# A change to a kernel

A Trainium2 kernel in raw Bass. Each change is traced through the code before it is run; then its result is given, and at the end why.

## The inputs

From the reference program:

~~~python
D_MODEL = 1024
BATCH = 1
SEQ = 128
DEPTH = 1
DEC_BATCH = 1
DEC_SEQ = 2048
PAST_LEN = 128
GRID_W = 64
D_MIX = D_MODEL
D_ATT = D_MIX // 2
D_CONV = D_MIX - D_ATT
HEAD_DIM = 64
V_DIM = 2 * HEAD_DIM
N_ATT_HEADS = D_ATT // V_DIM
CONV_W = 3
ROPE_FREQS = HEAD_DIM // 4
ROPE_BASE = 10000.0
Q_BLOCK = 128
EPS = 1e-6
SPLITS = (D_ATT, D_ATT, D_ATT, D_ATT, D_CONV, D_CONV, D_CONV, D_CONV)
D_IN = sum(SPLITS)
kernel_name = "hymba_diffattn_shortconv_dit_step"
_drawn_inputs = setup_inputs
def setup_inputs(seed: int = 0) -> dict:
    key = jax.random.key(seed)
    ks = jax.random.split(key, 20)
    f = jnp.float32
    nrm = lambda k, s, sc: jax.random.normal(k, s, f) * sc
    return {
        "x_prompt": nrm(ks[0], (BATCH, SEQ, D_MODEL), 1.0),
        "x_sample": nrm(ks[1], (DEC_BATCH, DEC_SEQ, D_MODEL), 1.0),
        "cache_k": nrm(ks[2], (DEC_BATCH, DEPTH, PAST_LEN, N_ATT_HEADS, 2, HEAD_DIM), 1.0),
        "cache_v": nrm(ks[3], (DEC_BATCH, DEPTH, PAST_LEN, N_ATT_HEADS, V_DIM), 1.0),
        "c": nrm(ks[4], (DEC_BATCH, D_MODEL), 1.0),
        "c_ctx": nrm(ks[5], (D_MODEL,), 1.0),
        "norm_w": 1.0 + nrm(ks[6], (DEPTH, D_MODEL), 0.02),
        "w_ada": nrm(ks[7], (DEPTH, D_MODEL, 3 * D_MODEL), 0.5 * D_MODEL ** -0.5),
        "b_ada": nrm(ks[8], (DEPTH, 3 * D_MODEL), 0.02),
        "w_in": nrm(ks[9], (DEPTH, D_MODEL, D_IN), D_MODEL ** -0.5),
        "q_norm_w": 1.0 + nrm(ks[10], (DEPTH, HEAD_DIM), 0.02),
        "k_norm_w": 1.0 + nrm(ks[11], (DEPTH, HEAD_DIM), 0.02),
        "lambda_q1": nrm(ks[12], (DEPTH, HEAD_DIM), 0.1),
        "lambda_k1": nrm(ks[13], (DEPTH, HEAD_DIM), 0.1),
        "lambda_q2": nrm(ks[14], (DEPTH, HEAD_DIM), 0.1),
        "lambda_k2": nrm(ks[15], (DEPTH, HEAD_DIM), 0.1),
        "subln_w": 1.0 + nrm(ks[16], (DEPTH, V_DIM), 0.02),
        "conv_w": nrm(ks[17], (DEPTH, CONV_W, D_CONV), CONV_W ** -0.5),
        "conv_b": nrm(ks[18], (DEPTH, D_CONV), 0.02),
        "w_out": nrm(ks[19], (DEPTH, D_MIX, D_MODEL), D_MIX ** -0.5),
    }
def setup_inputs(seed=0):
    import zlib
    import numpy as np
    out = dict(_drawn_inputs(seed))
    spreads = {}
    factors = {'cache_k': 8.0,
     'cache_v': 8.0,
     'norm_w': 2.843,
     'q_norm_w': 8.0,
     'k_norm_w': 2.739,
     'lambda_q1': 8.0,
     'lambda_k1': 4.597,
     'lambda_q2': 64.0,
     'lambda_k2': 8.0,
     'subln_w': 64.0,
     'conv_b': 26.682}
    for name, (base, spread) in spreads.items():
        noise = np.random.default_rng([zlib.crc32(name.encode()), seed]).standard_normal(out[name].shape)
        drawn = base * np.exp(spread * noise) if base else spread * noise
        out[name] = __import__('jax').numpy.asarray(drawn.astype(out[name].dtype))
    for name, factor in factors.items():
        out[name] = (out[name] * factor).astype(out[name].dtype)
    return out
~~~

## The kernel

This version passes the check below. Parts that the changes do not touch are left out, as marked.

~~~python
import math
from contextlib import ExitStack
import numpy as np
import concourse.bass as bass
from concourse import mybir
F32 = mybir.dt.float32
F32R = mybir.dt.float32r
ALU = mybir.AluOpType
ACT = mybir.ActivationFunctionType
AX = mybir.AxisListType
P = 128
D = 1024
DJ = D // P
SAMPLE, PROMPT, CACHE = 2048, 128, 128
T = SAMPLE + PROMPT
KEYS = SAMPLE + CACHE
KCOLS = KEYS + PROMPT
H = 4
HD = 64
N = 512
NG = -(-T // N)
GW = -(-T // (NG * 64)) * 64
GROUPS = [(g * GW, min(GW, T - g * GW)) for g in range(NG)]
# ... lines 24 to 26 left out
XGROUPS = [(g * XG, XG) for g in range(SAMPLE // XG)] + [(SAMPLE, PROMPT)]
KT = KEYS // P
TILES = T // P
EPS = 1e-6
LAM_INIT = 0.8 - 0.6 * math.exp(-0.3 * 0)
BANKS = 5
# ... lines 33 to 35 left out
QT = SAMPLE // P
NORM_AT = {2: 0, 4: 1, 5: 2, 6: 3}
ITS = H * QT // 4
TGROUPS = [(0, 4), (4, 4), (8, 4), (12, 4), (16, 1)]
PIECES = [(0, 1024), (1024, SAMPLE), (SAMPLE, KEYS)]
S_COMB, S_TR, S_PV, S_OUT = 2, 3, 5, 7
NT = H * QT
def wait(eng, sem, value):
    if isinstance(value, int) and value <= 0:
        return
# ... lines 46 to 52 stand in the diff
    with ctx:
        def sb(name, shape, dt=F32, c=ctx):
            return c.enter_context(nc.sbuf_tensor(name, shape, dt))
        def sem(name):
            return ctx.enter_context(nc.semaphore(name))
        ps = ctx.enter_context(nc.psum_tensor("ps", [P, 8, N], F32))
# ... lines 59 to 65 left out
        sc = sb("sc", [P, DJ, 2])
# ... lines 67 to 90 left out
        with ExitStack() as bctx:
            kb = sb("kb", [P, 2, 2, KEYS], F32R, bctx)
            qb = sb("qb", [P, 4, 2, 2, P], F32R, bctx)
# ... lines 94 to 110 stand in the diff
            sb("pad0", [P, 2 * KEYS - 2 * DJ * P - H * N], F32, cctx)
            wo = sb("wo", [P, DJ, 2, DJ, P], F32R, cctx)
# ... lines 113 to 120 left out
        xs = scr[:, 0:4096].rearrange("p (b j t) -> p b j t", b=2, j=DJ)
        xsq = scr[:, 4096:6144].rearrange("p (j t) -> p j t", j=DJ)
# ... lines 123 to 128 stand in the diff
        sig = scr[:, 0:2 * N].rearrange("p (b n) -> p b n", b=2)
        gs, ccs, cc_, chi, clo = (scr[:, i * N:(i + 1) * N] for i in range(2, 7))
# ... lines 131 to 133 left out
        gcb = scr[:, g0:g0 + T]
        def useq(tg):
            c0, n = GROUPS[tg]
            return [(ub, c0, slice(0, n))] if tg < TG else [(ub, c0, slice(0, SPLIT)), (up, 0, slice(SPLIT, n))]
# ... lines 138 to 143 left out
        s_raw2 = [sem(f"s_raw2{i}") for i in range(2)]
# ... lines 145 to 150 stand in the diff
        lam_e = sem("lam_e")
# ... lines 152 to 155 left out
        sum_mm = sem("sum_mm")
# ... lines 157 to 164 left out
        z_mm = sem("z_mm")
        z_used = sem("z_used")
        hi_ready = sem("hi_ready")
# ... lines 168 to 174 stand in the diff
        zr_ready = sem("zr_ready")
        sig_ready = sem("sig_ready")
        cvc = sem("cvc")
        tapped = sem("tapped")
        s_p = sem("s_p")
        s_k = sem("s_k")
        s_v = [sem(f"s_v{i}") for i in range(2)]
        s_q = [sem(f"s_q{i}") for i in range(4)]
        pr_mm = sem("pr_mm")
        pr_v = sem("pr_v")
        pr_a = sem("pr_a")
# ... lines 186 to 200 left out
        e0_done = sem("e0_done")
# ... lines 202 to 209 stand in the diff
        c_raw = [sem(f"c_raw{i}") for i in range(2)]
# ... lines 211 to 227 left out
        V_UNITS = TILES
# ... lines 229 to 231 left out
        XN = len(XGROUPS)
# ... lines 233 to 236 left out
        def f32(ap):
            return ap.bitcast(F32)
        def r32(ap):
            return ap.bitcast(F32R)
        def v_tiles(g):
            return range(max(0, 2 * g - 3), 2 * g - 1) if g < XN else range(2 * g - 3, TILES)
        def trbank(g):
            cnt = TGROUPS[g][1]
            return ps[:, 5 + g % 2, 0:cnt * P] if g < 4 else ps[:, 4, 2 * P:(2 + cnt) * P]
        @block.sync
        def _(sp):
# ... lines 248 to 252 left out
            def load_ada(hf):
                wait(sp, mod_mm, hf - 1)
# ... lines 255 to 257 left out
            sp.dma_start(vraw.rearrange("p (h t) -> p h t", h=H),
                         a["cache_k"].rearrange("h p t -> p h t")).then_inc(s_craw, 16)
            load_ada(1)
            sp.dma_start(xs[:, 0], a["xT"][:, :, 0:XG]).then_inc(s_x[0], 16)
            sp.wait_ge(hi_ready, 1)
            sp.wait_ge(lo_ready, 1)
# ... lines 264 to 276 stand in the diff
            load_w(1, 1)
# ... lines 278 to 284 left out
            for g in range(1, XN + 1):
                if g + 1 < XN:
# ... lines 287 to 292 left out
                if g == XN:
                    sp.wait_ge(hlo_ready, XN)
# ... lines 295 to 307 stand in the diff
                    if u == 2:
# ... lines 309 to 314 left out
                    if u == NG - 1:
                        sp.dma_start(a["new_k"][h], qt1[u % 2][:, SPLIT:n]).then_inc(aux_stored, 16)
                    sp.wait_ge(q_lo, QK_UNITS * h + u + 1)
                    dst = spill["k"] if u < NG else spill["q"]
                    for hl, src in ((0, qhi), (1, qlo)):
                        sp.dma_start(dst[h, hl, :, c0:c0 + n], src[u % 2][:, 0:n]).then_inc(q_stored[u % 2], 16)
            def load_q(t, head, col):
                for ver in range(2):
                    for hl in range(2):
                        half = HD * (hl ^ ver)
                        sp.dma_start(f32(qb[half:half + HD, t, ver]),
                                     spill["q"][head, hl, :, col:col + P].rearrange("(m d) t -> d m t", m=2))\
                            .then_inc(s_q[t], 16)
            def load_k(head):
                for hl in range(2):
                    for k0, k1, c0 in ((0, SAMPLE, 0), (SAMPLE, KEYS, T)):
                        sp.dma_start(f32(kb[HD * hl:HD * hl + HD, head % 2, :, k0:k1]),
# ... lines 332 to 339 stand in the diff
                        for ver in range(2):
                            half = HD * (hl ^ ver)
                            sp.dma_start(f32(qp[half:half + HD, ver, 2 * head:2 * head + 2]),
                                         spill["q"][head, hl, :, SAMPLE:T].rearrange("(m d) t -> d m t", m=2))\
                                .then_inc(s_p, 16)
# ... lines 345 to 351 stand in the diff
                for hl, src in ((0, chi), (1, clo)):
                    sp.dma_start(spill["cv"][f, hl, :, c0:c0 + n], src[:, 0:n]).then_inc(stored, 16)
            for f in range(H):
                c = CVC + CV * f
                for tg in range(NG):
# ... lines 357 to 366 left out
                    sp.wait_ge(z_used, CV0 + CV_UNITS * f + CV * tg + 1)
                    sp.dma_start(spill["ga"][f, :, c0:c0 + n], gs[:, 0:n]).then_inc(aux_stored, 16)
                    if tg == TG and f + 1 < H:
                        sp.wait_ge(w_lo, c + 6)
                        load_w(c + 7, 0)
# ... lines 372 to 379 stand in the diff
            store_conv(H - 1, TG - 1)
            load_q(1, 0, P)
            load_q(2, 0, 2 * P)
            store_conv(H - 1, TG)
# ... lines 384 to 390 stand in the diff
                wait(sp, c_wlo, n - 1)
                sp.dma_start(worw[:, n % 2], a["w_out"][n]).then_inc(c_raw[n % 2], 16)
            for it in range(ITS):
                head = it // 4
                for t in range(4):
# ... lines 396 to 401 left out
                    if it % 4 == 0 and head > 0 and t == 3:
                        sp.wait_ge(pv_mm, 4 * it - 1)
                        load_v(head, 0)
                    if it % 4 == 1 and head > 0 and t == 0:
                        sp.wait_ge(pv_mm, 4 * (it - 1))
# ... lines 407 to 459 left out
        def _(pool):
# ... lines 461 to 463 left out
            def qk_unit(h, u, unit=True, lo=True):
                k = QK_UNITS * h + u
                b = u % 2
                if unit:
                    n = GROUPS[u % NG][1]
                    t1, t2 = qt1[b][:, 0:n], qt2[b][:, 0:n]
                    cols = slice(GROUPS[u % NG][0], GROUPS[u % NG][0] + n)
# ... lines 471 to 522 left out
        def _(pe):
            def sums(k, n, lhsT, parts, bank):
                pe.wait_ge(sq_ready, k + 1)
                wait(pe, std_ready, k - 1)
                for j, part in enumerate(parts):
                    mm = pe.matmul(ps[:, bank, 0:n], lhsT, part, start=(j == 0), stop=(j == len(parts) - 1))
                mm.then_inc(sum_mm, 1)
            def passes(out, slot_of, rhs_of):
                todo = [(0, 0), (0, 1), (1, 0)]
                for i, (l, r) in enumerate(todo):
                    for j in range(DJ):
                        mm = pe.matmul(out, slot_of(l, j), rhs_of(r, j),
# ... lines 535 to 537 left out
            def mod_turn(hf):
                pe.wait_ge(mod_cp, hf + 1)
                for i in range(4 * hf, 4 * hf + 4):
                    mm = pe.transpose(ps[:, 7, 2 * i:2 * i + 2], modr[0:2, i * P:(i + 1) * P], ident[0:2, 0:2])
                mm.then_inc(mod_tr, 1)
            pe.wait_ge(sc_ready, 1)
            for hf in range(6):
                pe.wait_ge(s_wada[hf % 2], 16 * (hf // 2 + 1))
                wait(pe, mod_cp, hf - 4)
                for j in range(DJ):
                    mm = pe.matmul(ps[0:2, hf % BANKS, :], sc[:, j], wad[:, hf % 2, :, j, :],
# ... lines 549 to 586 left out
            with pe.Fori(0, H) as f:
                for tg in range(NG):
                    c0, n = GROUPS[tg]
                    for s in range(CV):
                        if tg == 0:
                            pe.wait_ge(w_lo, CVC + CV * f + s + 1)
                        pe.wait_ge(z_used, CV0 + CV_UNITS * f + CV * tg + s - 4)
                        passes(ps[:, (CV0 + s) % BANKS, 0:n], lambda l, j: w[:, CV_SLOT[s], l, j, :],
                               lambda r, j: hT[:, r, j, c0:c0 + n])
            def prompt_scores():
                pe.wait_ge(s_p, 16 * (6 * H + 1))
                pe.wait_ge(exp_done, 4 * NT)
                for m in range(2 * H):
                    for ver in range(2):
                        mm = pe.matmul(ps[:, m // 4, (m % 4) * P:(m % 4 + 1) * P], qp[:, ver, m], kp[:, m],
                                       start=(ver == 0), stop=(ver == 1))
                mm.then_inc(pr_mm, 1)
            def prompt_transposes():
                pe.wait_ge(pr_v, 7)
                for h in range(H):
# ... lines 607 to 635 stand in the diff
                for ver in range(2):
                    for c0 in range(k0, k1, N):
# ... lines 638 to 640 left out
                        mm = pe.matmul(out[:, c0 - k0:c1 - k0], qb[:, t, ver, m], keys, start=(ver == 0), stop=(ver == 1))
                return mm
            def step(it, t, sc=True, tr=True, tr_last=True, pv=True):
                n = 4 * it + t
                for p in range(4):
                    if sc:
                        if p == 0:
                            pe.wait_ge(s_q[t], 64 * (it + 1))
                            if t == 0:
                                pe.wait_ge(s_k, 64 * (it // 4 + 1))
                        wait(pe, exp_done, 4 * n + p - 1)
                        pair = ps[:, 2 * (p % 2):2 * (p % 2) + 2, :].rearrange("p c n -> p (c n)")
                        scores(it, t, pair, p // 2, *PIECES[p % 2]).then_inc(s_pair, 1)
                    if p == 0 and tr_last:
                        if sc or n == NT:
                            pe.wait_ge(expc_done, n)
                        transposes(n - 1 - S_TR, (t - 1 - S_TR) % 4, 4)
                    if pv:
# ... lines 659 to 676 stand in the diff
            for it in range(2):
                for t in range(4):
                    n = 4 * it + t
                    step(it, t, tr=n >= S_TR, tr_last=n > S_TR, pv=n >= S_PV)
            with pe.Fori(2, ITS) as it:
                for t in range(4):
                    step(it, t)
            prompt_scores()
            for n in range(NT, NT + S_PV):
# ... lines 686 to 690 left out
            def csums(k, n):
                pe.wait_ge(c_sq, k + 1)
                wait(pe, c_std, k - 1)
                pe.matmul(ps[:, 6 + k % 2, 0:n], ones, csq[:, k % 2, 0:n], start=True, stop=True).then_inc(c_sum, 1)
            def out_half(tg, o, half):
# ... lines 696 to 705 left out
                js = range(H) if half else range(H, DJ)
                for i, (l, r) in enumerate(((0, 0), (0, 1), (1, 0))):
                    for j in js:
                        mm = pe.matmul(ps[:, k % 4, 0:n], wo[:, o, l, j], mix[:, tg % 2, r, j, 0:n],
# ... lines 710 to 724 left out
        def _(act):
            act.wait_ge(s_const, 48)
            act.activation(sc[:].rearrange("p j v -> p (j v)"), c_in, ACT.Silu).then_inc(sc_ready, 1)
            act.wait_ge(lam_ch, 2)
            act.activation(lamt[:, 2:4], lamt[:, 0:2], ACT.Exp).then_inc(lam_e, 1)
            act.wait_ge(s_craw, 16)
            act.activation(r32(vhi), vraw, ACT.Copy).then_inc(hi_ready, 1)
            def w_split(c, buf, slot, ordinal):
                act.wait_ge(s_raw[buf], 16 * ordinal)
# ... lines 734 to 754 stand in the diff
                mod_copy(hf)
            def x_root(g):
                n = XGROUPS[g][1]
                act.wait_ge(sum_mm, g + 1)
                wait(act, rstd_ready, g)
                act.activation(xstd[:, 0:n], ps[:, 5 + g % 2, 0:n], ACT.Sqrt, scale=1.0 / D, bias=eps[:])\
# ... lines 761 to 766 left out
            for c in range(4):
                if c < 2:
                    w_split(c, c, c, 1)
                else:
                    act.wait_ge(s_raw2[c - 2], 16)
                    act.activation(w[:, c, 0], raw2[:, c - 2], ACT.Copy).then_inc(w_hi, 1)
            for g in range(XN):
                c0, n = XGROUPS[g]
                v = 0 if c0 < SAMPLE else 1
                tiles = list(v_tiles(g))
# ... lines 777 to 785 left out
                if 0 < g < XN - 1:
                    x_square(g + 1)
                for t in tiles[-1:]:
                    v_hi(t)
                if g + 1 < XN:
                    x_root(g + 1)
                if g == 1:
# ... lines 793 to 799 stand in the diff
                b = u % 2
                if sq:
                    n = GROUPS[u % NG][1]
                    act.wait_ge(z_mm, QK0 + k + 1)
                    act.wait_ge(sum_mm, XN + k - 1)
                    act.activation(qsq[b][:, 0:n], ps[:, (QK0 + u) % BANKS, 0:n], ACT.Square).then_inc(sq_ready, 1)
                if root:
                    n = GROUPS[(u - 1) % NG][1]
                    act.wait_ge(sum_mm, XN + k)
                    act.wait_ge(z_used, QK0 + k - 2)
                    act.activation(qrs[1 - b][:, 0:n], ps[:, 5 + (XN + u - 1) % 2, 0:n], ACT.Sqrt,
                                   scale=1.0 / HD, bias=eps[:]).then_inc(std_ready, 1)
                if u == 1 and sq:
                    act.wait_ge(z_mm, QK0 + QK_UNITS * h)
                    w_split(QKC + 2 * h + 1, 1, 0, 2 + h)
                if u == 6:
                    act.wait_ge(z_mm, QK0 + QK_UNITS * h + NG)
# ... lines 817 to 832 left out
            def conv(f, last):
# ... lines 834 to 836 left out
                for tg in range(NG):
                    n = GROUPS[tg][1]
                    for s in range(2):
                        act.wait_ge(z_mm, CV0 + CV_UNITS * f + CV * tg + s + 1)
                        act.wait_ge(z_used, CV0 + CV_UNITS * f + CV * (tg - 1) + s + 1)
                        act.activation(sig[:, s, 0:n], ps[:, (CV0 + s) % BANKS, 0:n], ACT.Sigmoid).then_inc(sig_ready, 1)
                if not last:
                    w_split(0, 0, CV_SLOT[0], 9 + 3 * f)
                    act.wait_ge(z_mm, CV0 + CV_UNITS * f + CV_UNITS - 3)
                    w_split(0, 1, CV_SLOT[1], 8 + 2 * f)
            conv(0, False)
            with act.Fori(1, H - 1) as f:
                conv(f, False)
            conv(H - 1, True)
            def prompt_exp():
                act.wait_ge(pr_v, 2)
# ... lines 853 to 859 stand in the diff
                act.wait_ge(pr_a, 3)
                act.dma_start(spill["att"][:, :, SAMPLE:T].rearrange("h p t -> p h t"),
                              pro[:].rearrange("p (h t) -> p h t", h=H)).then_inc(aux_stored, 16)
# ... lines 863 to 875 stand in the diff
                wait(act, att_stored[pb], 16 * (it - (2 if t == 1 else 1)))
                act.activation(atto[:, pb], ps[:, 7, pb * 2 * P:(pb + 1) * 2 * P], ACT.Copy).then_inc(att_evac, 1)
            def att_store(it, t):
# ... lines 879 to 882 left out
                if isinstance(it, int):
                    dst = spill["att"][u // 4, :, q0:q0 + 2 * P]
# ... lines 885 to 887 left out
            def step(it, t, sc=True, tr=True, tr_last=True, out=True):
                n = 4 * it + t
                b = t % 2
                for p in range(4):
                    m, c = p // 2, p % 2
                    if out and p == 0:
                        att_out(it, t)
                    if sc and p == 3:
                        act.wait_ge(mxc_done, n + 1)
                        wait(act, a_ready, 2 * (n - 1))
                        for mc in range(2):
                            dst = e0[:, t] if mc == 0 else e1[:, b]
                            em = act.activation(dst[:, SAMPLE:KEYS], ps[:, 4, mc * P:(mc + 1) * P], ACT.Exp,
                                                bias=stt[:, b, 0, 3 * mc + 2:3 * mc + 3],
                                                accum_out=stt[:, b, 1, 3 * mc + 2:3 * mc + 3])
                        em.then_inc(expc_done, 1)
                    if sc:
                        act.wait_ge(mx_done, 4 * n + p + 1)
                        if p == 0:
                            wait(act, t_mm, 5 * (n - 3))
                        if p == 2:
                            wait(act, a_ready, 2 * (n - 1) - 1)
                        if p == 3:
                            wait(act, a1_ready, n - 1)
                        dst = e0[:, t] if m == 0 else e1[:, b]
                        act.activation(dst[:, c * 1024:(c + 1) * 1024],
                                       ps[:, 2 * c:2 * c + 2, :].rearrange("p c n -> p (c n)"), ACT.Exp,
# ... lines 915 to 925 stand in the diff
            for it in range(3):
                for t in range(4):
                    n = 4 * it + t
                    step(it, t, tr=n >= S_TR, tr_last=n > S_TR, out=n >= S_OUT and t % 2 == 1)
            with act.Fori(3, ITS) as it:
                for t in range(4):
                    step(it, t, out=t % 2 == 1)
            for n in range(NT, NT + S_OUT - 1):
                step(n // 4, n % 4, sc=False, tr=n < NT + S_TR, tr_last=n <= NT + S_TR,
# ... lines 935 to 939 left out
                if n == NT + 2:
                    act.wait_ge(a_ready, 2 * NT)
                    act.wait_ge(a1_ready, NT)
# ... lines 943 to 979 left out
        def _(dve):
# ... lines 981 to 988 left out
            dve.tensor_tensor(lamt[:, 4:5], lamt[:, 3:4], lamt[:, 2:3], ALU.subtract).then_inc(lam_ch, 1)
            dve.wait_ge(lam_ch, 6)
            dve.tensor_scalar(lamc[:, 1:2], lamt[:, 4:5], -LAM_INIT, None, ALU.add).then_inc(lam_ch, 1)
            def cache_lo(i):
# ... lines 993 to 1005 stand in the diff
                wait(dve, xn_ready, g)
                dve.reciprocal(xrstd[:, 0:n], xstd[:, 0:n]).then_inc(rstd_ready, 1)
            dve.wait_ge(s_x[0], 16)
# ... lines 1009 to 1021 stand in the diff
                                      b_ada.rearrange("p (n o) -> p n o", o=1).to_broadcast([P, 24, 2]), ALU.add)\
# ... lines 1023 to 1031 left out
                c0 = XGROUPS[g][0]
                dve.tensor_copy(hT[:, 0, :, c0:c0 + n], x).then_inc(hhi_ready, 1)
# ... lines 1034 to 1051 stand in the diff
                comp = 1 - u // NG
                k = QK_UNITS * h + u
                b = u % 2
                rs, zn = qrs[b][:, 0:n], qzn[b][:, 0:n]
                dve.wait_ge(std_ready, XN + k + 1)
                dve.reciprocal(rs, rs).then_inc(rstd_ready, 1)
                dve.wait_ge(rstd_ready, XN + k + 1)
                wait(dve, p_t1, k)
                wait(dve, sh_ready, k - 1)
                dve.scalar_tensor_tensor(zn, ps[:, (QK0 + u) % BANKS, 0:n], qks[:, comp:comp + 1], rs,
                                         ALU.mult, ALU.mult).then_inc(z_used, 1)
                wait(dve, zr_ready, k)
                dve.wait_ge(z_used, QK0 + k + 1)
# ... lines 1065 to 1082 left out
            def conv_group(f, tg):
# ... lines 1084 to 1088 left out
                for i in range(3):
                    if i:
                        dve.wait_ge(cvc, base + i)
                    for seq, o, cols in useq(tg):
                        u = seq[:, o + i:o + i + cols.stop - cols.start]
                        if i == 0:
                            tap = dve.tensor_scalar(cc_[:, cols], u, wcol(0), wcol(3), ALU.mult, ALU.add)
                        else:
                            tap = dve.scalar_tensor_tensor(cc_[:, cols], u, wcol(i), cc_[:, cols], ALU.mult, ALU.add)
                    tap.then_inc(cvc, 1)
# ... lines 1099 to 1105 stand in the diff
            def conv(f, last):
                dve.wait_ge(cvc, 4 + 6 * NG * f)
# ... lines 1108 to 1110 left out
                for tg in range(NG):
# ... lines 1112 to 1115 left out
                    dve.wait_ge(aux_stored, 16 * (1 + H) + 16 * (NG * f + tg))
                    dve.tensor_tensor(gs[:, 0:n], z[0], sig[:, 0, 0:n], ALU.mult).then_inc(z_used, 1)
                    dve.wait_ge(sig_ready, 2 * (NG * f + tg) + 2)
                    g = gcb[:, c0:c0 + n]
                    dve.tensor_tensor(g, z[1], sig[:, 1, 0:n], ALU.mult).then_inc(z_used, 1)
                    dve.wait_ge(z_mm, z0 + 3)
                    dve.wait_ge(z_used, z0 + 2)
# ... lines 1123 to 1148 left out
            def prompt_maps():
                scores_p = maps(ps[:, 0:2, :].rearrange("p c n -> p (c n)"))
                dve.wait_ge(pr_mm, 1)
                dve.tensor_reduce(stp[:, 0], scores_p, AX.X, ALU.max).then_inc(pr_v, 1)
                dve.wait_ge(pr_v, 1)
                dve.tensor_tensor(maps(ep[:]), scores_p, wide(stp[:, 0]), ALU.subtract).then_inc(pr_v, 1)
                dve.wait_ge(pr_a, 1)
                dve.tensor_reduce(stp[:, 1], maps(ep[:]), AX.X, ALU.add).then_inc(pr_v, 1)
                dve.wait_ge(pr_v, 3)
                dve.reciprocal(stp[:, 2], stp[:, 1]).then_inc(pr_v, 1)
                dve.wait_ge(pr_v, 4)
                dve.tensor_tensor(stp[:, 3].rearrange("p (h m) -> p h m", m=2),
                                  stp[:, 2].rearrange("p (h m) -> p h m", m=2),
                                  lamc[:].rearrange("p (o m) -> p o m", o=1).to_broadcast([P, H, 2]), ALU.mult)\
                    .then_inc(pr_v, 1)
                dve.wait_ge(pr_v, 5)
                dve.tensor_tensor(maps(ep[:]), maps(ep[:]), wide(stp[:, 3]), ALU.mult).then_inc(pr_v, 1)
                dve.wait_ge(pr_v, 6)
# ... lines 1167 to 1185 stand in the diff
                dve.scalar_tensor_tensor(e0[:, t, k0:k1], e0[:, t, k0:k1], stt[:, t % 2, 7, c:c + 1],
                                         e1[:, t % 2, k0:k1], ALU.mult, ALU.add).then_inc(a_ready, 1)
            def bc(x):
# ... lines 1189 to 1195 stand in the diff
                    m, c = p // 2, p % 2
                    if sc:
                        dve.wait_ge(s_pair, 4 * n + p + 1)
                        if p == 0:
                            wait(dve, coef_done, n - 1)
                        dve.tensor_reduce(stt[:, b, 0, 3 * m + c:3 * m + c + 1],
                                          ps[:, 2 * c:2 * c + 2, :].rearrange("p c n -> p (c n)"), AX.X, ALU.max,
                                          negate=True).then_inc(mx_done, 1)
                    if p == 0 and comb:
                        combine(n - S_COMB, (t - S_COMB) % 4, 0)
                    if p == 0 and den:
                        dve.wait_ge(f_done, n)
# ... lines 1208 to 1225 stand in the diff
                        dve.tensor_reduce(stt[:, b, 5, 2:4], stt[:, b, 0, :].rearrange("p (m c) -> p m c", m=2), AX.X,
                                          ALU.min).then_inc(gm_done, 1)
                        dve.wait_ge(gm_done, n + 1)
                        dve.tensor_tensor(three(stt[:, b, 2, :]), bc(stt[:, b, 5, 2:4]), three(stt[:, b, 0, :]),
                                          ALU.subtract).then_inc(d_done, 1)
                    if p == 2 and comb:
                        combine(n - S_COMB, (t - S_COMB) % 4, 2)
                    if sc and p == 2:
# ... lines 1234 to 1246 stand in the diff
                    prompt_maps()
                if n == NT + 2:
# ... lines 1249 to 1255 stand in the diff
                n = GROUPS[tg][1]
# ... lines 1257 to 1294 left out
def _rope_tables():
# ... lines 1296 to 1303 left out
    for p in range(P):
        d = p % HD
        half, lower, i = d // 32, d % 32 < 16, d % 16
# ... lines 1307 to 1313 left out
def kernel(**inputs):
# ... lines 1315 to 1317 left out
    def cols(v):
# ... lines 1319 to 1328 left out
    small = np.concatenate([
        cols(x["norm_w"][0]), np.tile(x["q_norm_w"][0], 2)[:, None], np.tile(x["k_norm_w"][0], 2)[:, None],
# ... lines 1331 to 1352 left out
    for name, shape in (("y", [DJ, P, T]), ("new_k", [H, P, PROMPT]), ("new_v", [P, H * P])):
# ... lines 1354 to 1358 left out
    new_v = np.asarray(r["out_new_v"]).reshape(1, 1, PROMPT, H, P)
    return (np.ascontiguousarray(y[SAMPLE:])[None], np.ascontiguousarray(y[:SAMPLE])[None],
            np.ascontiguousarray(new_k), np.ascontiguousarray(new_v))
~~~

## The check

Each version is built for the chip and then run in the instruction-level simulator with its race detector on. The run must end, and the outputs must be finite and agree with the reference within bounds. A version can fail by a data race, a semaphore race, a deadlock, NaN or inf, wrong values, a read of memory that it has not written, or a refusal by the build. The simulator fills memory that was never written with NaN and refuses most reads of bytes that still belong to an earlier tile. The race detector takes semaphore waits and drains, with what follows from them, as order. Queue order serves between TensorE's matmuls and transposes, except in the row-tile case below; on another engine it does not order a compute instruction's write after an earlier compute instruction's read, whatever the distance. It also counts as data races, when nothing orders them, two engines on one PSUM bank and 32-partition quadrant, reads included; two matmuls from different row tiles of one tiling mode into one bank and quadrant; and two Pool instructions in which different Q7 cores both read or both write the same 16 partitions, the cores being counted from each operand's start partition. A wait on an engine's compute instruction covers its earlier compute instructions. Most reads of SBUF or PSUM bytes last written under another tensor's name are refused, padding included.

## Change 1, to the kernel above

~~~diff
--- before.py
+++ after.py
@@ -46,7 +46,7 @@
     eng.wait_ge(sem, value)
 def hymba_layer(nc, a):
     spill = {}
-    for name, shape in (("k", [H, 2, P, KCOLS]), ("q", [H, 2, P, T]), ("v", [H, P, KT + 1, 2, P]),
+    for name, shape in (("k", [H, 2, P, KCOLS]), ("q", [H, 2, P, T]), ("v", [H, P, TILES, P]),
                         ("ga", [H, P, T]), ("cv", [H, 2, P, T]), ("att", [H, P, T])):
         spill[name] = nc.dram_tensor(f"spill_{name}", shape, F32, kind="Internal").ap()
     ctx = ExitStack()
@@ -94,17 +94,19 @@
             e1 = sb("e1", [P, 2, KEYS], F32, bctx)
             e0 = sb("e0", [P, 4, KEYS], F32, bctx)
             stt = sb("stt", [P, 2, 8, 6], F32, bctx)
-            vb = sb("vb", [P, KT, 2, P], F32R, bctx)
-            at = sb("at", [P, 2, 2, KT, 2 * P], F32R, bctx)
+            vb = sb("vb", [P, KT, P], F32, bctx)
+            sb("vpad", [P, KT, P], F32, bctx)
+            at = sb("at", [P, 2, 2, KT, 2 * P], F32, bctx)
             atto = sb("atto", [P, 2, 2 * P], F32, bctx)
             stp = sb("stp", [P, 4, 2 * H], F32, bctx)
             qp = sb("qp", [P, 2, 2 * H, P], F32R, bctx)
             kp = sb("kp", [P, 2 * H, P], F32R, bctx)
-            vp = sb("vp", [P, H, 2, P], F32R, bctx)
+            vp = sb("vp", [P, H, P], F32, bctx)
             ep = sb("ep", [P, 2 * H * P], F32, bctx)
             ap_ = sb("ap", [P, H * P], F32, bctx)
-            atp = sb("atp", [P, 2, H, P], F32R, bctx)
+            atp = sb("atp", [P, H, P], F32, bctx)
             pro = sb("pro", [P, H * P], F32, bctx)
+            sb("ppad", [P, 2 * H * P], F32, bctx)
         with ExitStack() as cctx:
             worw = sb("worw", [P, 2, DJ, P], F32, cctx)
             atr = sb("atr", [P, H, N], F32, cctx)
@@ -123,6 +125,7 @@
         xstd, xrstd = scr[:, 6144:6400], scr[:, 6400:6656]
         vraw = scr[:, 4352:4864]
         vhi, vlo = scr[:, 6656:7168], scr[:, 7168:7680]
+        vout = [vhi, vlo]
         cosT, sinT = scr[:, 0:T], scr[:, T:2 * T]
         qsq, qhi, qlo = ([scr[:, 2 * T + (2 * i + b) * N:2 * T + (2 * i + b + 1) * N] for b in range(2)] for i in range(3))
         qrs, qzn, qt1, qt2 = ([qx[:, 2 * i + b] for b in range(2)] for i in range(4))
@@ -145,6 +148,7 @@
         s_craw = sem("s_craw")
         s_rope = sem("s_rope")
         stored = sem("stored")
+        v_stored = [sem(f"v_stored{i}") for i in range(2)]
         q_stored = [sem(f"q_stored{i}") for i in range(2)]
         aux_stored = sem("aux_stored")
         lam_ch = sem("lam_ch")
@@ -168,7 +172,6 @@
         lo_ready = sem("lo_ready")
         q_hi = sem("q_hi")
         q_lo = sem("q_lo")
-        nv_ready = sem("nv_ready")
         sh_ready = sem("sh_ready")
         p_t1 = sem("p_t1")
         p_t2 = sem("p_t2")
@@ -202,8 +205,8 @@
         a_ready = sem("a_ready")
         a1_ready = sem("a1_ready")
         t_mm = sem("t_mm")
-        t_hi = sem("t_hi")
-        t_lo = sem("t_lo")
+        t_act = sem("t_act")
+        t_dve = sem("t_dve")
         pv_mm = sem("pv_mm")
         att_evac = sem("att_evac")
         att_stored = [sem(f"att_stored{i}") for i in range(2)]
@@ -264,13 +267,7 @@
             for hl, src in ((0, vhi), (1, vlo)):
                 sp.dma_start(spill["k"][:, hl, :, T:KCOLS].rearrange("h p t -> p h t"),
                              src.rearrange("p (h t) -> p h t", h=H)).then_inc(stored, 16)
-            sp.dma_start(vraw, a["cache_v"]).then_inc(s_craw, 16)
             load_ada(2)
-            sp.wait_ge(hi_ready, 2)
-            sp.wait_ge(lo_ready, 2)
-            for hl, src in ((0, vhi), (1, vlo)):
-                sp.dma_start(spill["v"][:, :, KT - 1, hl, :].rearrange("h p e -> p h e"),
-                             src.rearrange("p (h e) -> p h e", h=H)).then_inc(stored, 16)
             load_ada(3)
             sp.dma_start(xs[:, 1], a["xT"][:, :, XG:2 * XG]).then_inc(s_x[1], 16)
             load_w(0, 0)
@@ -295,13 +292,10 @@
                     sp.wait_ge(sum_mm, XN)
                     sp.dma_start(scr[:, 0:2 * T], a["rope"]).then_inc(s_rope, 16)
                 for t in v_tiles(g):
-                    sp.wait_ge(hi_ready, 2 + t + 1)
                     sp.wait_ge(z_used, t + 1)
-                    for hl, src in ((0, vhi), (1, vlo)):
-                        sp.dma_start(spill["v"][:, :, t if t < TILES - 1 else KT, hl, :].rearrange("h p e -> p h e"),
-                                     src.rearrange("p (h e) -> p h e", h=H)).then_inc(stored, 16)
-            sp.wait_ge(nv_ready, 1)
-            sp.dma_start(a["new_v"], vraw).then_inc(aux_stored, 16)
+                    sp.dma_start(spill["v"][:, :, t, :].rearrange("h p e -> p h e"),
+                                 vout[t % 2].rearrange("p (h e) -> p h e", h=H)).then_inc(v_stored[t % 2], 16)
+            sp.dma_start(a["new_v"], vout[(TILES - 1) % 2]).then_inc(aux_stored, 16)
             for h in range(H):
                 for u in range(QK_UNITS):
                     c0, n = GROUPS[u % NG]
@@ -332,8 +326,10 @@
                                      spill["k"][head, hl, :, c0:c0 + k1 - k0].rearrange("(m d) t -> d m t", m=2))\
                             .then_inc(s_k, 16)
             def load_v(head, part):
-                j0, j1 = (0, 9) if part == 0 else (9, KT)
-                sp.dma_start(f32(vb[:, j0:j1]), spill["v"][head, :, j0:j1]).then_inc(s_v[part], 16)
+                j0, j1 = (0, 9) if part == 0 else (9, KT - 1)
+                sp.dma_start(vb[:, j0:j1], spill["v"][head, :, j0:j1]).then_inc(s_v[part], 16)
+                if part == 1:
+                    sp.dma_start(vb[:, KT - 1], a["cache_v"][:, head * P:(head + 1) * P]).then_inc(s_v[part], 16)
             def load_prompt():
                 for head in range(H):
                     for hl in range(2):
@@ -345,7 +341,7 @@
                         sp.dma_start(f32(kp[HD * hl:HD * hl + HD, 2 * head:2 * head + 2]),
                                      spill["k"][head, hl, :, SAMPLE:T].rearrange("(m d) t -> d m t", m=2))\
                             .then_inc(s_p, 16)
-                sp.dma_start(f32(vp[:]), spill["v"][:, :, KT].rearrange("h p l e -> p h l e")).then_inc(s_p, 16)
+                sp.dma_start(vp[:], spill["v"][:, :, TILES - 1].rearrange("h p e -> p h e")).then_inc(s_p, 16)
             def store_conv(f, tc):
                 c0, n = GROUPS[tc]
                 sp.wait_ge(cvc, 4 + 6 * (NG * f + tc) + 6)
@@ -372,8 +368,8 @@
                     for tc in ([] if tg == 0 else [tg - 1] if tg < TG else [TG - 1, TG] if f < H - 1 else []):
                         store_conv(f, tc)
             sp.wait_ge(z_mm, ALL)
-            sp.wait_ge(stored, 32 * (2 + V_UNITS))
             for i in range(2):
+                sp.wait_ge(v_stored[i], 16 * ((TILES + 1 - i) // 2))
                 sp.wait_ge(q_stored[i], 32 * H * QK_UNITS // 2)
             load_q(0, 0, 0)
             load_k(0)
@@ -384,7 +380,7 @@
             load_q(3, 0, 3 * P)
             load_v(0, 0)
             load_v(0, 1)
-            sp.wait_ge(stored, 32 * (2 + V_UNITS + H * NG))
+            sp.wait_ge(stored, 32 + 32 * H * NG)
             sp.wait_ge(aux_stored, 16 * (1 + H + H * NG))
             load_prompt()
             def load_wo(n):
@@ -607,29 +603,28 @@
                     mm = pe.transpose(ps[:, 2, h * P:(h + 1) * P], ap_[:, h * P:(h + 1) * P], ident)
                 mm.then_inc(pr_mm, 1)
             def prompt_product():
-                pe.wait_ge(pr_v, 8)
+                pe.wait_ge(pr_a, 2)
                 for h in range(H):
-                    for i, (l, r) in enumerate(((0, 0), (0, 1), (1, 0))):
-                        mm = pe.matmul(ps[:, 3, h * P:(h + 1) * P], vp[:, h, l], atp[:, r, h],
-                                       start=(i == 0), stop=(i == 2))
+                    mm = pe.matmul(ps[:, 3, h * P:(h + 1) * P], vp[:, h], atp[:, h], start=True, stop=True)
                 mm.then_inc(pr_mm, 1)
             def transposes(n, t, g):
                 j0, cnt = TGROUPS[g]
                 if g == 0:
                     pe.wait_ge(a_ready, 2 * (n + 1))
                     pe.wait_ge(a1_ready, n + 1)
-                wait(pe, t_lo, 5 * n + g - 1 if g in (2, 3) else 5 * n if g == 4 else 5 * (n - 1) + g + 3)
+                if g == 1:
+                    wait(pe, t_dve, n)
+                else:
+                    wait(pe, t_act, {0: 4 * n - 1, 2: 4 * n + 1, 3: 4 * n + 2, 4: 4 * n}[g])
                 for i in range(cnt):
                     mm = pe.transpose(trbank(g)[:, i * P:(i + 1) * P], e0[:, t, (j0 + i) * P:(j0 + i + 1) * P], ident)
                 mm.then_inc(t_mm, 1)
             def product(b, half, part):
                 js = (range(0, 9), range(9, KT))[half]
-                todo = [(j, l, r) for j in js for l, r in ((0, 0), (0, 1), (1, 0))]
-                cut = [0] + [len(todo) * i // 5 for i in (0, 1, 3, 5)] if half == 0 else [len(todo) * i // 4 for i in range(5)]
+                cut = (0, 0, 1, 5, 9) if half == 0 else (0, 2, 4, 6, 8)
                 for i in range(cut[part], cut[part + 1]):
-                    j, l, r = todo[i]
-                    mm = pe.matmul(ps[:, 7, b * 2 * P:(b + 1) * 2 * P], vb[:, j, l], at[:, b, r, j, :],
-                                   start=(half == 0 and i == 0), stop=(half == 1 and i == len(todo) - 1))
+                    mm = pe.matmul(ps[:, 7, b * 2 * P:(b + 1) * 2 * P], vb[:, js[i]], at[:, b, 0, js[i], :],
+                                   start=(half == 0 and i == 0), stop=(half == 1 and i == len(js) - 1))
                 if part == 3:
                     mm.then_inc(pv_mm, 1)
             def scores(it, t, out, m, k0, k1):
@@ -659,18 +654,19 @@
                         half = 1 - t % 2
                         b = 0 if t in (1, 2) else 1
                         if p == 1 - half:
-                            pe.wait_ge(s_v[half], 16 * ((it + (2 if t == 0 else 3)) // 4))
+                            pe.wait_ge(s_v[half], (32 if half else 16) * ((it + (2 if t == 0 else 3)) // 4))
                             if half == 0:
-                                pe.wait_ge(t_lo, 5 * (n - 4) + 3)
+                                pe.wait_ge(t_act, 4 * (n - 4) + 3)
                                 wait(pe, att_evac, 2 * it - (2 if t == 1 else 1))
                             else:
-                                pe.wait_ge(t_lo, 5 * (n - 4))
+                                pe.wait_ge(t_act, 4 * (n - 4))
+                                pe.wait_ge(t_dve, n - 4)
                         product(b, half, p)
                     if tr:
                         transposes(n - S_TR, (t - S_TR) % 4, p)
                     if sc and p == 1:
                         wait(pe, expc_done, n)
-                        wait(pe, t_lo, 5 * (n - S_TR))
+                        wait(pe, t_act, 4 * (n - S_TR))
                         scores(it, t, ps[:, 4, 0:P], 0, SAMPLE, KEYS)
                         scores(it, t, ps[:, 4, P:2 * P], 1, SAMPLE, KEYS).then_inc(s_ctx, 1)
             pe.wait_ge(z_used, ALL)
@@ -734,21 +730,21 @@
                 act.activation(w[:, slot, 0], raw[:, buf], ACT.Copy).then_inc(w_hi, 1)
             def v_hi(t):
                 act.wait_ge(z_mm, t + 1)
-                act.wait_ge(stored, 32 * (2 + t))
-                act.activation(r32(vhi), ps[:, t % BANKS, :], ACT.Copy).then_inc(hi_ready, 1)
+                if t < 2:
+                    act.wait_ge(stored, 32)
+                else:
+                    act.wait_ge(v_stored[t % 2], 16 * (t // 2))
+                act.activation(vout[t % 2], ps[:, t % BANKS, :], ACT.Copy).then_inc(z_used, 1)
             def x_square(g):
                 n = XGROUPS[g][1]
                 act.wait_ge(s_x[g % 2], 16 * (g // 2 + 1))
                 wait(act, sum_mm, g)
                 if g == 0:
-                    act.wait_ge(lo_ready, 2)
+                    act.wait_ge(lo_ready, 1)
                 act.activation(xsq[:, :, 0:n], xs[:, g % 2, :, 0:n], ACT.Square).then_inc(sq_ready, 1)
             def mod_copy(hf):
                 act.wait_ge(mod_mm, hf + 1)
                 act.activation(modr[0:2, hf * N:(hf + 1) * N], ps[0:2, hf % BANKS, :], ACT.Copy).then_inc(mod_cp, 1)
-            act.wait_ge(s_craw, 32)
-            act.wait_ge(stored, 32)
-            act.activation(r32(vhi), vraw, ACT.Copy).then_inc(hi_ready, 1)
             mod_copy(0)
             x_square(0)
             for hf in range(1, 4):
@@ -793,7 +789,8 @@
                     w_split(4, 0, 4, 2)
             for t in v_tiles(XN):
                 v_hi(t)
-            act.wait_ge(stored, 32 * (2 + V_UNITS))
+            for i in range(2):
+                act.wait_ge(v_stored[i], 16 * ((TILES + 1 - i) // 2))
             act.wait_ge(aux_stored, 16)
             def qk_unit(h, u, sq=True, root=True, hi=True):
                 k = QK_UNITS * h + u
@@ -853,7 +850,7 @@
                 act.activation(ep[:], ep[:], ACT.Exp).then_inc(pr_a, 1)
             def prompt_hi():
                 act.wait_ge(pr_mm, 2)
-                act.activation(atp[:, 0].rearrange("p h t -> p (h t)"), ps[:, 2, :], ACT.Copy).then_inc(pr_a, 1)
+                act.activation(atp[:].rearrange("p h t -> p (h t)"), ps[:, 2, :], ACT.Copy).then_inc(pr_a, 1)
             def prompt_out():
                 act.wait_ge(pr_mm, 3)
                 act.activation(pro[:], ps[:, 3, :], ACT.Copy).then_inc(pr_a, 1)
@@ -863,13 +860,13 @@
             def wo_hi(n):
                 act.wait_ge(c_raw[n % 2], 16 * (n // 2 + 1))
                 act.activation(wo[:, n, 0], worw[:, n % 2], ACT.Copy).then_inc(c_whi, 1)
-            def tr_hi(n, t, g):
+            def tr_act(n, t, g):
                 j0, cnt = TGROUPS[g]
                 act.wait_ge(t_mm, 5 * n + g + 1)
                 if g == 0 and t % 2 == 0:
                     wait(act, pv_mm, n - 2)
                 act.activation(at[:, t // 2, 0, j0:j0 + cnt, (t % 2) * P:(t % 2 + 1) * P],
-                               trbank(g).rearrange("p (j q) -> p j q", j=cnt), ACT.Copy).then_inc(t_hi, 1)
+                               trbank(g).rearrange("p (j q) -> p j q", j=cnt), ACT.Copy).then_inc(t_act, 1)
             def att_out(it, t):
                 pb = 1 if t == 1 else 0
                 act.wait_ge(pv_mm, 4 * it + t - S_PV)
@@ -915,11 +912,11 @@
                                        bias=stt[:, b, 0, 3 * m + c:3 * m + c + 1],
                                        accum_out=stt[:, b, 1, 3 * m + c:3 * m + c + 1]).then_inc(exp_done, 1)
                     if p == 0 and tr_last:
-                        tr_hi(n - 1 - S_TR, (t - 1 - S_TR) % 4, 4)
+                        tr_act(n - 1 - S_TR, (t - 1 - S_TR) % 4, 4)
                     if out and p == 0:
                         att_store(it, t)
-                    if tr:
-                        tr_hi(n - S_TR, (t - S_TR) % 4, p)
+                    if tr and p < 3:
+                        tr_act(n - S_TR, (t - S_TR) % 4, p)
                 if sc:
                     act.wait_ge(d_done, n + 1)
                     act.activation(stt[:, b, 3, :], stt[:, b, 2, :], ACT.Exp).then_inc(f_done, 1)
@@ -993,13 +990,9 @@
                 dve.wait_ge(hi_ready, i + 1)
                 dve.tensor_tensor(r32(vlo), vraw, vhi, ALU.subtract).then_inc(lo_ready, 1)
             cache_lo(0)
-            cache_lo(1)
             def w_split(c, buf, slot, src=raw):
                 dve.wait_ge(w_hi, c + 1)
                 dve.tensor_tensor(w[:, slot, 1], src[:, buf], f32(w[:, slot, 0]), ALU.subtract).then_inc(w_lo, 1)
-            def v_lo(t):
-                dve.wait_ge(hi_ready, 2 + t + 1)
-                dve.tensor_tensor(r32(vlo), ps[:, t % BANKS, :], vhi, ALU.subtract).then_inc(z_used, 1)
             def x_recip(g):
                 n = XGROUPS[g][1]
                 dve.wait_ge(std_ready, g + 1)
@@ -1009,13 +1002,10 @@
             x_recip(0)
             for g in range(XN):
                 n = XGROUPS[g][1]
-                tiles = list(v_tiles(g))
                 dve.wait_ge(rstd_ready, g + 1)
                 x = xs[:, g % 2, :, 0:n]
                 dve.tensor_tensor(x, x, xrstd[:, 0:n].rearrange("p (o t) -> p o t", o=1).to_broadcast([P, DJ, n]),
                                   ALU.mult).then_inc(xn_ready, 1)
-                for t in tiles[:-1]:
-                    v_lo(t)
                 if g == 0:
                     dve.wait_ge(mod_tr, 6)
                     dve.tensor_tensor(mod[:], ps[:, 7, 0:48].rearrange("p (n v) -> p n v", v=2),
@@ -1034,18 +1024,10 @@
                 dve.wait_ge(hhi_ready, g + 1)
                 dve.tensor_tensor(hT[:, 1, :, c0:c0 + n], x, f32(hT[:, 0, :, c0:c0 + n]), ALU.subtract)\
                     .then_inc(hlo_ready, 1)
-                for t in tiles[-1:]:
-                    v_lo(t)
                 if g + 1 < XN:
                     x_recip(g + 1)
                 if g == 1:
                     w_split(4, 0, 4)
-            v_lo(TILES - 2)
-            dve.wait_ge(z_mm, TILES)
-            dve.wait_ge(hi_ready, 2 + TILES)
-            dve.wait_ge(sum_mm, XN)
-            dve.tensor_copy(vraw, ps[:, (TILES - 1) % BANKS, :]).then_inc(nv_ready, 1)
-            v_lo(TILES - 1)
             dve.wait_ge(lam_ch, 7)
             def qk_unit(h, u):
                 n = GROUPS[u % NG][1]
@@ -1099,7 +1081,7 @@
                 dve.wait_ge(cvc, base + 3)
                 dve.tensor_tensor(cc_[:, 0:n], cc_[:, 0:n], gcb[:, c0:c0 + n], ALU.mult).then_inc(cvc, 1)
                 dve.wait_ge(cvc, base + 4)
-                dve.wait_ge(stored, 32 * (2 + V_UNITS) + 32 * (NG * f + tg))
+                dve.wait_ge(stored, 32 + 32 * (NG * f + tg))
                 dve.tensor_copy(r32(chi[:, 0:n]), cc_[:, 0:n]).then_inc(cvc, 1)
                 dve.wait_ge(cvc, base + 5)
                 dve.tensor_tensor(r32(clo[:, 0:n]), cc_[:, 0:n], chi[:, 0:n], ALU.subtract).then_inc(cvc, 1)
@@ -1167,19 +1149,16 @@
                 eh = ep[:].rearrange("p (h m t) -> p h m t", h=H, m=2)
                 dve.tensor_tensor(ap_[:].rearrange("p (h t) -> p h t", h=H), eh[:, :, 0], eh[:, :, 1], ALU.add)\
                     .then_inc(pr_v, 1)
-            def prompt_lo():
-                dve.wait_ge(pr_a, 2)
-                dve.tensor_tensor(atp[:, 1].rearrange("p h t -> p (h t)"), ps[:, 2, :],
-                                  f32(atp[:, 0]).rearrange("p h t -> p (h t)"), ALU.subtract).then_inc(pr_v, 1)
             def wo_lo(n):
                 dve.wait_ge(c_whi, n + 1)
                 dve.tensor_tensor(wo[:, n, 1], worw[:, n % 2], f32(wo[:, n, 0]), ALU.subtract).then_inc(c_wlo, 1)
-            def tr_lo(n, t, g):
-                j0, cnt = TGROUPS[g]
-                dve.wait_ge(t_hi, 5 * n + g + 1)
-                cols = slice((t % 2) * P, (t % 2 + 1) * P)
-                dve.tensor_tensor(at[:, t // 2, 1, j0:j0 + cnt, cols], trbank(g).rearrange("p (j q) -> p j q", j=cnt),
-                                  f32(at[:, t // 2, 0, j0:j0 + cnt, cols]), ALU.subtract).then_inc(t_lo, 1)
+            def tr_dve(n, t):
+                j0, cnt = TGROUPS[3]
+                dve.wait_ge(t_mm, 5 * n + 4)
+                if t % 2 == 0:
+                    wait(dve, pv_mm, n - 2)
+                dve.tensor_copy(at[:, t // 2, 0, j0:j0 + cnt, (t % 2) * P:(t % 2 + 1) * P],
+                                trbank(3).rearrange("p (j q) -> p j q", j=cnt)).then_inc(t_dve, 1)
             def combine(n, t, c):
                 k0, k1 = PIECES[c]
                 dve.wait_ge(e1_done, 3 * n + (1 if c == 0 else 2))
@@ -1189,7 +1168,7 @@
                 return x.rearrange("p (m o) -> p m o", o=1).to_broadcast([P, 2, 3])
             def three(x):
                 return x.rearrange("p (m c) -> p m c", m=2)
-            def step(it, t, sc=True, den=True, comb=True, tr=True, tr_last=True):
+            def step(it, t, sc=True, den=True, comb=True, tr_last=True):
                 n = 4 * it + t
                 b = t % 2
                 for p in range(4):
@@ -1208,18 +1187,14 @@
                         dve.tensor_tensor(stt[:, 1 - b, 4, :], stt[:, 1 - b, 3, :], stt[:, 1 - b, 1, :], ALU.mult)\
                             .then_inc(fz_done, 1)
                     if p == 0 and tr_last:
-                        tr_lo(n - 1 - S_TR, (t - 1 - S_TR) % 4, 3)
+                        tr_dve(n - 1 - S_TR, (t - 1 - S_TR) % 4)
                     if p == 0 and den:
                         dve.wait_ge(fz_done, n)
                         dve.tensor_reduce(stt[:, 1 - b, 5, 0:2], three(stt[:, 1 - b, 4, :]), AX.X, ALU.add)\
                             .then_inc(den_done, 1)
-                    if p == 0 and tr_last:
-                        tr_lo(n - 1 - S_TR, (t - 1 - S_TR) % 4, 4)
                     if p == 0 and den:
                         dve.wait_ge(den_done, n)
                         dve.reciprocal(stt[:, 1 - b, 6, 0:2], stt[:, 1 - b, 5, 0:2]).then_inc(rden_done, 1)
-                    if p > 0 and tr:
-                        tr_lo(n - S_TR, (t - S_TR) % 4, p - 1)
                     if p == 3 and sc:
                         dve.wait_ge(mxc_done, n + 1)
                         dve.wait_ge(mx_done, 4 * n + 4)
@@ -1234,13 +1209,15 @@
                         dve.wait_ge(s_ctx, n + 1)
                         dve.tensor_reduce(stt[:, b, 0, 2:6:3], ps[:, 4, 0:2 * P].rearrange("p (m k) -> p m k", m=2), AX.X,
                                           ALU.max, negate=True).then_inc(mxc_done, 1)
-            for t in range(4):
-                step(0, t, den=t >= 1, comb=t >= S_COMB, tr=t >= S_TR, tr_last=t > S_TR)
-            with dve.Fori(1, ITS) as it:
+            for it in range(2):
+                for t in range(4):
+                    n = 4 * it + t
+                    step(it, t, den=n >= 1, comb=n >= S_COMB, tr_last=n > S_TR)
+            with dve.Fori(2, ITS) as it:
                 for t in range(4):
                     step(it, t)
             for n in range(NT, NT + S_TR + 1):
-                step(n // 4, n % 4, sc=False, den=n == NT, comb=n < NT + S_COMB, tr=n < NT + S_TR)
+                step(n // 4, n % 4, sc=False, den=n == NT, comb=n < NT + S_COMB, tr_last=n <= NT + S_TR)
                 if n == NT:
                     wo_lo(0)
                     wo_lo(1)
@@ -1249,7 +1226,6 @@
                     wo_lo(2)
                     wo_lo(3)
                 if n == NT + 3:
-                    prompt_lo()
                     for o in range(4, DJ):
                         wo_lo(o)
             def norm(tg, h):
~~~

### Trace

1. Hunks in order.
- `spill["v"]` becomes [H, P, 17, P].
- `vb`, `vp`, `atp` lose the hi/lo axis and become F32; `at` becomes F32; `vpad` and `ppad` are added.
- `vout = [vhi, vlo]`; `v_stored[2]` is added, `nv_ready` dropped, and `t_hi/t_lo` become `t_act/t_dve`.
- SP: the cache_v split is gone, V tiles are stored from `vout[t % 2]`, and new_v comes from `vout[0]`. `load_v` takes tile 16 from `cache_v`, and the `stored` bases become 32.
- PE: the prompt product waits `pr_a` 2; transposes, product and context scores have new waits and cuts; `s_v[1]` counts 32 per head.
- ACT: `v_hi` increments `z_used`; `tr_act` serves groups 0, 1, 2, 4.
- DVE: `v_lo`, `cache_lo(1)`, the nv copy and `prompt_lo` are removed; `tr_dve` serves group 3; two iterations are unrolled.

2. Layout. Old `vb` was 17·2·128 = 4352 elements; `vb` plus `vpad` is 2176 + 2176. `vp` and `atp` each shrink by 512, and `ppad` returns 1024. Only `ep`, `ap_` and `atp` move, down by at least 512 elements into bytes of the old `vp`/`ep`/`ap_`. Their first writes follow `pr_mm` 1, hence `s_p`, hence SP's waits on `stored` and `aux_stored`. Nothing reads the pads or `at[:, :, 1]`. Total space is unchanged.

3. V staging, first trips. Tiles 0 and 1 wait `stored` 32, which is both cache-K stores that read `vhi` and `vlo`. Tile 2 waits `v_stored[0]` 16 and tile 3 waits `v_stored[1]` 16. Tile 16 waits `v_stored[0]` 128, which is the eight stores of tiles 0 to 14. SP issues store t after `z_used` t+1, so one store per parity is in flight. The Trainium skill asks for one semaphore per in-flight DMA slot, and this keeps that.

4. Does `vraw` still collide with `xsq` (4352:4864 inside 4096:6144)? `x_square(0)` waits `lo_ready` 1. That follows DVE's read, and DVE had waited `hi_ready` 1 for ACT's own read. The second cache DMA is gone, so nothing rewrites `vraw`. Closed.

5. Last V trip. Tile 16 has parity 0, and `vout[(17-1) % 2]` is the same buffer. SP has passed `z_used` 17 when it issues new_v. ACT then waits `v_stored[0]` 16·9 = 144, `v_stored[1]` 16·8 = 128 and `aux_stored` 16 before the QK units. `qlo` (from 6400) overlays `vhi` and `vlo`; its source values derive from QK chains that follow ACT's waits. The stores and new_v are finished by then.

6. `z_used` now has two incrementing engines. Can ACT and DVE increments mix? ACT supplies 1 to 17. DVE's first increment comes after `dve.wait_ge(std_ready, XN + k + 1)`, which ACT signals in `qk_unit` after every `v_hi`. A wait on an engine's compute instruction covers its earlier compute instructions. PSUM bank t % 5 is now read by ACT alone, so that increment is enough for PE's reuse.

7. `stored` is now 32 plus 32 per conv store. DVE's `32 + 32 * (NG*f + tg)` guards `chi` and `clo` after the previous group's store, and SP's last wait is 32 + 32·20. `load_k(0)` reads cache K in DRAM without a direct wait on `stored`. SP's `z_used` wait follows `v_hi(0)`, which waited `stored` 32. Ordered.

8. V shapes and contents. `spill["v"][head, :, 0:9]` and `9:16` fit `vb[:, 0:9]` and `vb[:, 9:16]`. Tile 16 comes from `cache_v[:, head*P:(head+1)*P]`, whose (h e) columns the old split also used. The prompt tile is index 16, loaded into `vp`. Part 1 has two DMAs, so 32 per head matches PE's `(32 if half else 16)`. Head h's reload waits `pv_mm` 16h−1 (part 0) and 16h (part 1), which are the final halves of the previous head. Both operands of each product are F32, so the dtypes agree.

9. Evacuation counts. ACT's order at step n is group 4 of tile n−4, then groups 0, 1, 2 of tile n−3. For tile m the counts are 4m+1, 4m+2, 4m+3 for groups 0, 1, 2 and 4m+4 for group 4. PE's waits:
- g0 (bank 5): 4m−1, group 2 of tile m−1.
- g1 (bank 6): `t_dve` m, group 3 of tile m−1.
- g2 (bank 5): 4m+1, group 0.
- g3 (bank 6): 4m+2, group 1, so ACT has left bank 6 before DVE's input is written.
- g4 (bank 4): 4m, the previous group 4.

By the Trainium skill, two engines on one bank and quadrant collide, reads included. In bank 6 ACT's g1 read precedes PE's g3 write, and DVE's g3 read precedes the next g1. In bank 4, g4 waits `expc_done`, and the context scores wait `t_act` 4(n−3), group 4 of tile n−4. No two engines overlap there.

10. Product waits. At n=5 (t=1), half 0 needs j 0..8, groups 0 to 2 of tiles 0 and 1: `t_act` 4·1+3 = 7. At n=6, half 1 needs j 9..16: `t_act` 8 and `t_dve` 2. At n=68, half 1 waits 256 and 64, which is all tiles. Cuts (0,0,1,5,9) cover nine blocks and begin at p=1, where half 0's wait stands; (0,2,4,6,8) cover eight from p=0. Start and stop fall on the first and last block of a pair. Pairs do not interleave in bank 7, so clearing the bank's bits hurts no open group.

11. `at` reuse. Tile m even waits `pv_mm` m−2 on ACT at g0 and on DVE in `tr_dve`. The pair (m−4, m−3) ends at count 2·((m−4)/2 + 1) = m−2. Odd tiles follow their even neighbour on each engine. For DVE, m=2 at n=6 gives 0 and is skipped; m=4 is at n=8, the first `Fori` trip, value 2.

12. Is there a cycle? PE's g1 in step n needs `tr_dve(n-4)`, issued at DVE step n p=0, which needs g3 from PE step n−1 and `s_pair` 4n+1, already posted. `tr_dve`'s `pv_mm` need is met at PE step n−2. ACT's g4 and g0 are at p=0, before PE p=2 and p=3 need them. In the tail, DVE n=64..67 handles tiles 60..63 and ACT's g4 the same. The old g1 wait also fell on group 3 at that DVE position, so the prompt work gains no new edge. No cycle.

13. Removed DVE waits. `stt` reuse rests on `f_done` and `coef_done`, not on `tr_lo`. `wo_lo(4..7)` may overlay `e0`, depending on the placement of `wo`. DVE passes `t_mm` 319 in `tr_dve(63)` first, beyond tile 62's last transpose at 315; only tile 63's single group-4 transpose of slot 3 can remain. With `wo` at 2·KEYS from the start of `kb`, it ends inside slot 2. That placement is inferred from `pad0`.

14. Prompt. PE's `pr_a` 2 covers ACT's copy of `ps[:, 2, :]` into `atp`. The old `pr_v` 8 already implied `pr_a` 2, so this waits on less and still on the only writer. Bank 3 is written by the product and read by ACT after `pr_mm` 3.

15. Weighing. No fault was met. The riskiest access is DVE's new read of bank 6 beside ACT's. It closes through g3's `t_act` 4m+2 wait and g1's `wait(pe, t_dve, n)`. Residual doubt lies in left-out tail lines. The forecast is a pass.

Verdict before the run: it passes the check (chance of passing: 86 in 100).

### Result

The version passed the check. It also gave the right result on a Trainium2 chip.

## Why change 1 passed

A near version failed with a semaphore race:

~~~text
SemaphoreRace: Activation (I-5472) waits for semaphore $113 stored >= 64, which can be met by SP (I-87) (incremented it to 64) and also by SP (I-89) (incremented it to 80): on hardware the wait may pass after either.
~~~

From that version to this one:

~~~diff
--- before.py
+++ after.py
@@ -127,5 +127,4 @@
         vhi, vlo = scr[:, 6656:7168], scr[:, 7168:7680]
         vout = [vhi, vlo]
-        V_STORED = 32 + 16 * TILES
         cosT, sinT = scr[:, 0:T], scr[:, T:2 * T]
         qsq, qhi, qlo = ([scr[:, 2 * T + (2 * i + b) * N:2 * T + (2 * i + b + 1) * N] for b in range(2)] for i in range(3))
@@ -150,4 +149,5 @@
         s_rope = sem("s_rope")
         stored = sem("stored")
+        v_stored = [sem(f"v_stored{i}") for i in range(2)]
         q_stored = [sem(f"q_stored{i}") for i in range(2)]
         aux_stored = sem("aux_stored")
@@ -295,5 +295,5 @@
                     sp.wait_ge(z_used, t + 1)
                     sp.dma_start(spill["v"][:, :, t, :].rearrange("h p e -> p h e"),
-                                 vout[t % 2].rearrange("p (h e) -> p h e", h=H)).then_inc(stored, 16)
+                                 vout[t % 2].rearrange("p (h e) -> p h e", h=H)).then_inc(v_stored[t % 2], 16)
             sp.dma_start(a["new_v"], vout[(TILES - 1) % 2]).then_inc(aux_stored, 16)
             for h in range(H):
@@ -369,6 +369,6 @@
                         store_conv(f, tc)
             sp.wait_ge(z_mm, ALL)
-            sp.wait_ge(stored, V_STORED)
             for i in range(2):
+                sp.wait_ge(v_stored[i], 16 * ((TILES + 1 - i) // 2))
                 sp.wait_ge(q_stored[i], 32 * H * QK_UNITS // 2)
             load_q(0, 0, 0)
@@ -381,5 +381,5 @@
             load_v(0, 0)
             load_v(0, 1)
-            sp.wait_ge(stored, V_STORED + 32 * H * NG)
+            sp.wait_ge(stored, 32 + 32 * H * NG)
             sp.wait_ge(aux_stored, 16 * (1 + H + H * NG))
             load_prompt()
@@ -731,5 +731,8 @@
             def v_hi(t):
                 act.wait_ge(z_mm, t + 1)
-                act.wait_ge(stored, 32 + 16 * max(0, t - 1))
+                if t < 2:
+                    act.wait_ge(stored, 32)
+                else:
+                    act.wait_ge(v_stored[t % 2], 16 * (t // 2))
                 act.activation(vout[t % 2], ps[:, t % BANKS, :], ACT.Copy).then_inc(z_used, 1)
             def x_square(g):
@@ -787,5 +790,6 @@
             for t in v_tiles(XN):
                 v_hi(t)
-            act.wait_ge(stored, V_STORED)
+            for i in range(2):
+                act.wait_ge(v_stored[i], 16 * ((TILES + 1 - i) // 2))
             act.wait_ge(aux_stored, 16)
             def qk_unit(h, u, sq=True, root=True, hi=True):
@@ -1078,5 +1082,5 @@
                 dve.tensor_tensor(cc_[:, 0:n], cc_[:, 0:n], gcb[:, c0:c0 + n], ALU.mult).then_inc(cvc, 1)
                 dve.wait_ge(cvc, base + 4)
-                dve.wait_ge(stored, V_STORED + 32 * (NG * f + tg))
+                dve.wait_ge(stored, 32 + 32 * (NG * f + tg))
                 dve.tensor_copy(r32(chi[:, 0:n]), cc_[:, 0:n]).then_inc(cvc, 1)
                 dve.wait_ge(cvc, base + 5)
~~~

The easiest place to break was the completion count of the V stores. After the change two stores can be in flight at once, one from `vhi` and one from `vlo`, because `v_hi(t)` only has to wait for the store two tiles earlier.

In the near version both added 16 to `stored`, after 32 from the cache-K stores. `v_hi(3)` waited for 32 + 16·2 = 64, meaning the stores of tiles 0 and 1. The message gives that wait as met by SP I-87 (to 64) and also by I-89 (to 80). Likely these are the stores of tiles 1 and 2; the message names no tiles. Store 2 needs only `z_used` 3, so nothing orders its increment after ACT's wait for 64, nor after store 1's increment, which that wait counts.

The passing version counts each parity apart: `.then_inc(v_stored[t % 2], 16)` and `act.wait_ge(v_stored[t % 2], 16 * (t // 2))`. Store t+2 is issued only after `z_used` t+3, which ACT posts after that wait, so one store per semaphore is in flight. `stored` is left with the K and conv stores.

The deciding rule is the message's, and the Trainium skill's DMA page agrees: two DMAs in flight sharing a semaphore can fill each other's count, so each slot that is waited for separately here needs its own.

The trace in hindsight. The forecast was right. Step 3 decided it, with one store per parity in flight, the point the near version got wrong; steps 5 and 7 carry the final counts: `v_stored` 144 and 128, `stored` 32 plus 32 per conv store.

Recounted, the bank 5, 6 and 4 waits, the product cuts and the `pv_mm` limits hold. Step 2 is false in one point: `pro` moves as well as `ep`, `ap_` and `atp`, down by 1024 elements into the old `atp`, because both `vp` and `atp` before it shrink. Its first write follows `pr_mm` 3, so the conclusion stands. Step 12 is loose: the context scores need group 4 already at PE p=1, and PE p=3 needs ACT's group 1, which is at ACT p=1; neither makes a cycle.

Step 13 rested on a placement inferred from `pad0`, and the tail part of step 12 on lines only partly printed. The result settles those doubts for the simulator, and the chip run gave the right result.

To carry over. When a change gives a DMA-drained staging buffer a second slot, check whether two stores can now be in flight on one semaphore, and give each slot its own count with final waits recomputed per slot.
